# A change to a kernel

A Trainium2 kernel in raw Bass for eight cores. Each change is traced through the code before it is run; then its result is given, and at the end why.

## The inputs

From the reference program:

~~~python
D_MODEL = 1024
BATCH = 32
SEQ = 2048
DEPTH = 1
DEC_BATCH = 32
DEC_SEQ = 32
PAST_LEN = 4096
CHUNK = 64
D_MIX = D_MODEL
D_LRU = D_MIX // 2
D_CONV = D_MIX - D_LRU
LRU_HEADS = 8
LRU_HEAD_DIM = D_LRU // LRU_HEADS
LRU_CONV_W = 4
LRU_C = 8.0
CM_KERNEL = 31
D_FF = ((8 * D_MODEL // 3 + 127) // 128) * 128
N_MOD = 9
EPS = 1e-6
ADA_SCALE = 0.02
kernel_name = "hybrid_rglru_conformer_stream_step"
def setup_inputs(seed: int = 0) -> dict:
    key = jax.random.key(seed)
    ks = jax.random.split(key, 40)
    def nrm(k, shape, scale):
        return jax.random.normal(k, shape, jnp.float32) * scale
    def gain(k, shape):
        return 1.0 + 0.1 * jax.random.normal(k, shape, jnp.float32)
    u = jax.random.uniform(ks[21], (DEPTH, D_LRU), jnp.float32, minval=0.9, maxval=0.999)
    a_base = u ** (1.0 / LRU_C)
    lru_lambda = jnp.log(a_base) - jnp.log1p(-a_base)
    return {
        "x_prompt": nrm(ks[0], (BATCH, SEQ, D_MODEL), 1.0),
        "x_sample": nrm(ks[1], (DEC_BATCH, DEC_SEQ, D_MODEL), 1.0),
        "state_lru_h": nrm(ks[2], (DEPTH, DEC_BATCH, D_LRU), 0.5),
        "state_lru_conv": nrm(ks[3], (DEPTH, DEC_BATCH, LRU_CONV_W - 1, D_LRU), 1.0),
        "state_cm_conv": nrm(ks[4], (DEPTH, DEC_BATCH, CM_KERNEL - 1, D_CONV), 1.0),
        "c_prompt": nrm(ks[5], (BATCH, D_MODEL), 1.0),
        "c_sample": nrm(ks[6], (DEC_BATCH, D_MODEL), 1.0),
        "w_ada": nrm(ks[7], (DEPTH, D_MODEL, N_MOD * D_MODEL), ADA_SCALE),
        "b_ada": nrm(ks[8], (DEPTH, N_MOD * D_MODEL), 0.01),
        "ffn1_g": gain(ks[9], (DEPTH, D_MODEL)),
        "ffn1_wg": nrm(ks[10], (DEPTH, D_MODEL, D_FF), D_MODEL ** -0.5),
        "ffn1_wu": nrm(ks[11], (DEPTH, D_MODEL, D_FF), D_MODEL ** -0.5),
        "ffn1_wd": nrm(ks[12], (DEPTH, D_FF, D_MODEL), D_FF ** -0.5),
        "mix_g": gain(ks[13], (DEPTH, D_MODEL)),
        "w_in": nrm(ks[14], (DEPTH, D_MODEL, 2 * D_LRU + 2 * D_CONV), D_MODEL ** -0.5),
        "lru_conv_w": nrm(ks[15], (DEPTH, LRU_CONV_W, D_LRU), LRU_CONV_W ** -0.5),
        "lru_conv_b": nrm(ks[16], (DEPTH, D_LRU), 0.01),
        "lru_wa": nrm(ks[17], (DEPTH, LRU_HEADS, LRU_HEAD_DIM, LRU_HEAD_DIM), LRU_HEAD_DIM ** -0.5),
        "lru_ba": nrm(ks[18], (DEPTH, D_LRU), 0.01),
        "lru_wx": nrm(ks[19], (DEPTH, LRU_HEADS, LRU_HEAD_DIM, LRU_HEAD_DIM), LRU_HEAD_DIM ** -0.5),
        "lru_bx": nrm(ks[20], (DEPTH, D_LRU), 0.01),
        "lru_lambda": lru_lambda,
        "cm_dw_w": nrm(ks[22], (DEPTH, CM_KERNEL, D_CONV), CM_KERNEL ** -0.5),
        "cm_dw_b": nrm(ks[23], (DEPTH, D_CONV), 0.01),
        "cm_ln_g": gain(ks[24], (DEPTH, D_CONV)),
        "cm_ln_b": nrm(ks[25], (DEPTH, D_CONV), 0.01),
        "out_g_lru": gain(ks[26], (DEPTH, D_LRU)),
        "out_g_conv": gain(ks[27], (DEPTH, D_CONV)),
        "w_out": nrm(ks[28], (DEPTH, D_MIX, D_MODEL), D_MIX ** -0.5),
        "ffn2_g": gain(ks[29], (DEPTH, D_MODEL)),
        "ffn2_wg": nrm(ks[30], (DEPTH, D_MODEL, D_FF), D_MODEL ** -0.5),
        "ffn2_wu": nrm(ks[31], (DEPTH, D_MODEL, D_FF), D_MODEL ** -0.5),
        "ffn2_wd": nrm(ks[32], (DEPTH, D_FF, D_MODEL), D_FF ** -0.5),
        "final_g": gain(ks[33], (D_MODEL,)),
    }
~~~

## The kernel

This version passes the check below. Parts that the changes do not touch are left out, as marked.

~~~python
import contextlib
import numpy as np
import concourse.bass as bass
import concourse.mybir as mybir
from concourse.bass_utils import run_bass_kernel_spmd
F32 = mybir.dt.float32
BF16 = mybir.dt.bfloat16
AF = mybir.ActivationFunctionType
ALU = mybir.AluOpType
NCORES = 8
D = 1024
DFF = 2816
NJ = DFF // 128
DL = 512
SEQ = 2048
DSEQ = 32
NPT = 4 * SEQ
NST = 4 * DSEQ
NTOK = NPT + NST
NSEQ = 8
EPS = 1e-6
TINY = 1e-18
NT = 512
NTILE = 17
NRES = 14
NSLOT = 2 * NTILE - NRES
RING = 4
KINDS = [1, 0, 2, 4, 3, 5, 7, 6, 8]
SETS = dict(silu="silu_and_others", gelu="gelu_apprx_tanh_and_others", ln="natural_log_exp_and_others")
TAB = 9 * 8 + 3 * 8 + 8 + 4 * 44 + 4 * 16
def ntok(t):
    return NT if t < 15 else 384 if t == 15 else 256
def col0(t):
    return NT * t if t <= 15 else 8064
def segs(t):
    if t < 16:
        return [(min(t // 4, 3), 0, ntok(t), 0)]
    return [(3, 0, 128, 0)] + [(4 + i, 128 + 32 * i, 32, 1 + i) for i in range(4)]
def fresh(t):
    return t < 16 and t % 4 == 0
def ends(t):
    return t in (3, 7, 11, 16)
def cu_width(t):
    return 30 * len(segs(t)) + ntok(t)
def pass1(q):
    out = []
    for u in range(NJ):
        out.append(("gu", q, u))
        if q and u == 0:
            out.append(("xsplit", q - 1))
        if q and u == 1:
            out.append(("xstat", q - 1))
        if 3 <= u <= 17 and u % 2:
            out.append(("fs", q + 1, (u - 3) // 2))
        if 1 <= q <= 12 and u in (7, 13):
            out.append(("mods", 12 + 2 * (q - 1) + (u == 13)))
        if u == 19:
            out.append(("fsplit", q + 1))
        if u == 20:
            out.append(("fstat", q + 1))
    out += [("ln",), ("frs", q + 1)]
    if q == NRES - 1:
# ... lines 63 to 70 left out
def slot(s):
# ... lines 72 to 127 left out
    M = m0 is not None
# ... lines 129 to 160 left out
ORDER = []
# ... lines 162 to 167 left out
BANK = {}
XW = {}
SQ = {}
AD = {}
HL = {}
_bn = [0] * 8
_hlb = []
def _bank(b, *key):
    BANK[key] = (b, _bn[b])
    _bn[b] += 1
def _square(key, k):
    SQ[key] = len(SQ)
    if k:
        AD[key] = len(AD)
XSTORE = {}
_xst = [0, 0, 0]
HEAD = [("mods", u) for u in range(8)] + [("fs", 0, k) for k in range(8)] + [("fsplit", 0), ("fstat", 0)]
# ... lines 185 to 189 left out
    elif _k in ("zl", "zc"):
# ... lines 191 to 199 left out
    elif _k in ("fstat", "xstat", "x2stat"):
        _bank(4, _k, *_a)
    elif _k in ("lns", "lst"):
# ... lines 203 to 218 left out
XWORDER = sorted(XW, key=XW.get)
HLORDER = sorted(HL, key=HL.get)
SPLITS = [k for k in HLORDER if k[0] not in ("lns", "lst")]
def hl_bank(key):
    if key[0] in ("lns", "lst"):
        return BANK[key[0], 1, key[1]]
    return BANK[key]
class Own:
    def __init__(self, eng, sem):
        self.eng, self.sem, self.n = eng, sem, 0
    def step(self, ins):
        ins.then_inc(self.sem, 1)
        self.n += 1
        return self.n
    def wait(self, v=None):
        self.eng.wait_ge(self.sem, self.n if v is None else v)
def build_program():
# ... lines 236 to 238 left out
    def din(name, shape):
        return nc.dram_tensor(name, list(shape), F32, kind="ExternalInput").ap()
    def dout(name, shape):
        return nc.dram_tensor(name, list(shape), F32, kind="ExternalOutput").ap()
    def dint(name, shape, dt=F32):
        return nc.dram_tensor(name, list(shape), dt, kind="Internal").ap()
    def sem(name):
        return es.enter_context(nc.semaphore(name))
# ... lines 247 to 251 left out
    wgu = [din("wgu%d" % i, [NJ, 128, 2048]) for i in (1, 2)]
    wdd = [din("wdd%d" % i, [128, 8 * NJ * 128]) for i in (1, 2)]
    wind = din("wind", [128, 16 * 8 * 128])
    woutd = din("woutd", [128, 8 * 8 * 128])
    wabd = din("wabd", [128, 2 * 4 * 128])
    wcvd = din("wcvd", [128, 16 * 8 * 32])
# ... lines 258 to 264 left out
    WB = [dint("wb%d" % i, [33, 128, 2112], BF16)[:, :, 0:2048] for i in (1, 2)]
    winb = dint("winb", [8, 128, 2112], BF16)[:, :, 0:2048]
    woutb = dint("woutb", [4, 128, 2112], BF16)[:, :, 0:2048]
    wabb = dint("wabb", [128, 1088], BF16)[:, 0:1024]
    wcvb = dint("wcvb", [2, 128, 2112], BF16)[:, :, 0:2048]
    PS = [es.enter_context(nc.psum_tensor("ps%d" % i, [128, 512], F32)) for i in range(8)]
    def sb(name, shape, dt, off):
        return nc.alloc_sbuf_tensor_at(name, list(shape), dt, offset=base + off)
    def size(shape, dt):
        return int(np.prod(shape[1:])) * (2 if dt == BF16 else 4)
    class Lay:
        def __init__(self, off):
            self.off = off
        def __call__(self, name, shape, dt):
            o = self.off
            self.off += (size(shape, dt) + 31) & ~31
            assert base + self.off <= nc.sbuf_usable_end, (name, self.off)
            return sb(name, shape, dt, o)
    OV = 90112 + 45056
# ... lines 284 to 286 left out
    L = Lay(0)
# ... lines 288 to 296 left out
    MT = sb("MT", [128, 8, NT], BF16, o)
    iy = L("iy", [128, 4, NT], F32)
    gl = L("gl", [128, 4, NT], F32)
    v = L("v", [128, 4, NT], F32)
    R = L("R", [128, 4, 540], BF16)
    LX = L("LX", [128, 516], F32)
    CU = L("CU", [128, 544], BF16)
    yb = L("yb", [128, NT], BF16)
    rsM = L("rsM", [128, NT], F32)
    rsC = L("rsC", [128, NT], F32)
    tC = L("tC", [128, NT], F32)
    cmo = L("cmo", [128, 5, 30], F32)
    LCO = L("LCO", [128, 4, NSEQ, 3], F32)
    LHO = L("LHO", [128, 4, NSEQ], F32)
    assert L.off <= OV, L.off
    L = Lay(OV)
    hT = L("hT", [128, 8, NT], BF16)
    aT = L("aT", [128, NJ, NT], BF16)
    X = L("X", [128, 8, NT], F32)
# ... lines 316 to 320 left out
    cTf = sb("cTf", [128, 8, NSEQ], F32, o)
    sq = [L("sq%d" % i, [128, NT], F32) for i in range(2)]
    o = L.off
    S3 = L("S3", [128, NT], F32)
    rsB = L("rsB", [128, NT], F32)
    slab1 = sb("slab11", [128, 8, 256], BF16, o)
    rsA = L("rsA", [128, NT], F32)
    o = L.off
    hl = [L("hl%d" % i, [128, NT], BF16) for i in range(2)]
    cmh = sb("cmh", [128, 4, 120], F32, o)
    ones = L("ones", [128, 128], BF16)
    MOD = L("MOD", [128, 9, 8, NSEQ], F32)
    tab = L("tab", [128, TAB], F32)
    cT = L("cT", [128, 8, NSEQ], BF16)
    der = L("der", [128, 4, 4], F32)
    hst = L("hst", [128, 4, 5], F32)
    LXH = L("LXH", [128, 4, 15], F32)
    CUH = L("CUH", [128, 4, 150], BF16)
    zc = L("zc", [128, 32], F32)
    epsc = L("epsc", [128, 1], F32)
    onec = L("onec", [128, 1], F32)
    T = [tC, rsB]
# ... lines 343 to 347 left out
    def vs(c, i):
        return v5[:, c, i:i + 1]
    d_tab, d_c, d_cmh = sem("d_tab"), sem("d_c"), sem("d_cmh")
    d_slab0 = [sem("d_slab%d" % i) for i in range(11)]
    d_slab1 = sem("d_slab11")
    d_X = [sem("d_X%d" % i) for i in range(2)]
    d_wgu = [sem("d_wgu%d" % i) for i in range(NJ)]
    d_wd = [sem("d_wd%d" % i) for i in range(11)]
    d_copy = sem("d_copy")
    d_cast = [sem("d_cast%d" % i) for i in range(2)]
    d_w = [sem("d_w%d" % i) for i in range(RING)]
    d_mw = [sem("d_mw%d" % i) for i in range(4)]
    d_xw = [sem("d_xw%d" % i) for i in range(3)]
    d_xst = [sem("d_xst%d" % i) for i in range(3)]
    d_x2 = [sem("d_x2_%d" % i) for i in range(8)]
    d_y = [sem("d_y%d" % i) for i in range(8)]
    d_row, d_rsF = sem("d_row"), sem("d_rsF")
    d_R = [sem("d_R%d" % i) for i in range(4)]
    d_cmo, d_fin = sem("d_cmo"), sem("d_fin")
    s_cT, s_con, s_tab, s_der = sem("s_cT"), sem("s_con"), sem("s_tab"), sem("s_der")
    s_full = {b: sem("s_full%d" % b) for b in range(4, 8)}
    s_ev = {b: sem("s_ev%d" % b) for b in range(4, 8)}
    s_g, s_u, s_sg, s_at, s_wd, s_dn, s_dne = [sem("s_" + n) for n in ("g", "u", "sg", "at", "wd", "dn", "dne")]
    s_sq, s_add, s_vs, s_hl = sem("s_sq"), sem("s_add"), sem("s_vs"), sem("s_hl")
    s_rsA, s_h, s_rsF, s_fr = sem("s_rsA"), sem("s_h"), sem("s_rsF"), sem("s_fr")
    s_rsC, s_tr, s_a, s_am, s_be, s_b, s_sc, s_hs = [sem("s_" + n) for n in ("rsC", "tr", "a", "am", "be", "b", "sc", "hs")]
    s_gl, s_lo, s_lm, s_ln, s_cs, s_cv, s_yb, s_ix = [sem("s_" + n) for n in ("gl", "lo", "lm", "ln", "cs", "cv", "yb", "ix")]
    s_mt, s_l2, s_fin, s_y, s_cmo = sem("s_mt"), sem("s_l2"), sem("s_fin"), sem("s_y"), sem("s_cmo")
    s_act, s_dve, s_pool = sem("s_act"), sem("s_dve"), sem("s_pool")
    def MODS(n):
        return 4 * n
    def hl_ready(e, key):
        if key[0] == "lns":
            e.wait_ge(s_vs, 3 * key[1] + 3)
            e.wait_ge(s_add, AD["lnq", key[1], 3] + 1)
        elif key[0] == "lst":
            e.wait_ge(s_add, AD["csq", key[1], 3] + 1)
            e.wait_ge(s_add, AD["lsq", key[1], 3] + 1)
        else:
            e.wait_ge(s_hl, 2 * SPLITS.index(key) + 2)
    def hl_free(e, key):
        if HL[key]:
            b, n = hl_bank(HLORDER[HL[key] - 1])
            e.wait_ge(s_full[b], n + 1)
    def xw_ready(e, st):
        e.wait_ge(d_xw[XW[st] % 3], 16 * (XW[st] // 3 + 1))
    def x1_stored(e, t, n):
        i, c = XSTORE[t, n]
        e.wait_ge(d_xst[i], 16 * c)
    block = es.enter_context(nc.Block())
    @block.tensor
    def _(e):
        def take(b, *key):
            n = BANK[key][1]
            if n:
                e.wait_ge(s_ev[b], n)
            return PS[b]
        def piece(q, p):
            P = 33 * (q - NRES) + p
            e.wait_ge(d_w[P % RING], 16 * (P // RING + 1))
            return ring[P % RING]
# ... lines 409 to 451 left out
        def mods(u):
            P = take(7, "mods", u)
            if u < 11:
                sl = slab0[u]
                e.wait_ge(d_slab0[u], 16)
            elif u == 11:
                sl = slab0[0]
                e.wait_ge(d_slab0[0], 32)
            else:
                sl = slab1
                e.wait_ge(d_slab1, 16 * (u - 11))
            for c in range(2):
                for k in range(8):
                    ins = e.matmul(P[:, 8 * c:8 * c + 8], lhsT=sl[:, k, 128 * c:128 * c + 128], rhs=cT[:, k, :],
                                   start=(k == 0), stop=(k == 7))
            ins.then_inc(s_full[7], 1)
        def pair(key, t):
            nt = ntok(t)
            hl_ready(e, key)
            P = take(4, *key)
            e.matmul(P[:, 0:nt], lhsT=ones[:], rhs=hl[0][:, 0:nt], start=True, stop=False)
            e.matmul(P[:, 0:nt], lhsT=ones[:], rhs=hl[1][:, 0:nt], start=False, stop=True).then_inc(s_full[4], 1)
        def two(key):
            nt = ntok(key[1])
            hl_ready(e, key)
            for i in range(2):
                P = take(6 + i, key[0], i, key[1])
                e.matmul(P[:, 0:nt], lhsT=ones[:], rhs=hl[i][:, 0:nt], start=True, stop=True).then_inc(s_full[6 + i], 1)
        def zmm(b, name, i, t, c, col):
            nt = ntok(t)
            P = take(b, name, i, t, c)
            for k in range(8):
                ins = e.matmul(P[:, 0:nt], lhsT=Win[:, col, k, :], rhs=hTm[:, k, 0:nt], start=(k == 0), stop=(k == 7))
            ins.then_inc(s_full[b], 1)
        def cn(m, c):
            w = cu_width(m) - 30
            e.wait_ge(d_R[c], 256 * (m + 1))
            P = take(6, "cn", m, c)
            for k in range(8):
                for g in range(4):
                    ins = e.matmul(P[32 * g:32 * g + 32, 0:w], lhsT=Wcv[:, 4 * c + g, k, :], rhs=R[:, g, 4 * k:4 * k + w],
                                   start=(k == 0), stop=(k == 7))
            ins.then_inc(s_full[6], 1)
        def wo(m, n):
            nt = ntok(m)
            if n == 0:
                e.wait_ge(s_mt, 8 * m + 8)
            P = take(4 + n % 2, "wo", m, n)
            for k in range(8):
                ins = e.matmul(P[:, 0:nt], lhsT=Wout[:, n, k, :], rhs=MT[:, k, 0:nt], start=(k == 0), stop=(k == 7))
            ins.then_inc(s_full[4 + n % 2], 1)
        e.wait_ge(s_cT, 1)
        e.wait_ge(s_con, 1)
        for st in HEAD + ORDER:
# ... lines 506 to 534 left out
            elif k == "g":
                m, c = a
                if a == (0, 0):
                    e.wait_ge(d_mw[2], 16)
                e.wait_ge(s_yb, 4 * m + c + 1)
                for i in range(2):
                    P = take(4 + i, "g", i, m, c)
                    e.matmul(P[:, 0:ntok(m)], lhsT=Wab[:, i, c, :], rhs=yb[:, 0:ntok(m)],
                             start=True, stop=True).then_inc(s_full[4 + i], 1)
    @block.scalar
    def _(e):
        own = Own(e, s_act)
        def full(b, *key):
            e.wait_ge(s_full[b], BANK[key][1] + 1)
            return PS[b]
        def square(st, src, nt, S):
            if st[2] == 0:
                dst = S
            else:
                dst = sq[AD[st] % 2]
                if AD[st] >= 2:
                    e.wait_ge(s_add, AD[st] - 1)
            e.activation(out=dst[:, 0:nt], in_=src, func=AF.Square).then_inc(s_sq, 1)
        def split_done(key):
            e.wait_ge(s_hl, 2 * SPLITS.index(key) + 2)
        def root(dst, b, key, n, nt, done):
            P = full(b, *key)
            e.activation(out=dst[:, 0:nt], in_=P[:, 0:nt], func=AF.Ln, scale=1.0 / n, bias=epsc[:, 0:1]).then_inc(s_ev[b], 1)
            e.wait_ge(s_ev[b], BANK[key][1] + 1)
            e.activation(out=dst[:, 0:nt], in_=dst[:, 0:nt], func=AF.Exp, scale=-0.5).then_inc(done, 1)
        e.wait_ge(d_c, 16)
        e.activation(out=cT[:], in_=cTf[:], func=AF.Silu).then_inc(s_cT, 1)
        e.wait_ge(d_tab, 16)
        e.wait_ge(s_con, 1)
        nc.scalar.preload_act_table_set(SETS["ln"])
        own.step(e.activation(out=der[:, :, 2], in_=v5[:, :, 7], func=AF.Exp, scale=-1.0))
        own.wait()
        e.activation(out=der[:, :, 2], in_=der[:, :, 2], func=AF.Ln, bias=onec[:, 0:1]).then_inc(s_der, 1)
        for st in HEAD + [("ln",), ("frs", 0), ("silu",)] + ORDER:
            k, a = st[0], st[1:]
            if k in SETS:
                nc.scalar.preload_act_table_set(SETS[k])
            elif k == "gu":
# ... lines 578 to 580 left out
                if J >= 2:
                    e.wait_ge(s_at, J - 1)
                e.activation(out=sg[J % 2][:, 0:nt], in_=PS[2 * (u % 2)][:, 0:nt], func=AF.Silu).then_inc(s_sg, 1)
            elif k == "fs":
                t, c = a
# ... lines 586 to 618 left out
            elif k == "x2s":
                m, n = a
                nt, c0 = ntok(m), col0(m)
                e.wait_ge(s_ev[4 + n % 2], BANK["wo", m, n][1] + 1)
                if n == 0:
                    e.wait_ge(s_add, AD["csq", m, 3] + 1)
# ... lines 625 to 666 left out
            elif k == "lsq":
                m, c = a
                e.wait_ge(s_lo, 4 * m + c + 1)
                if c == 0:
                    e.wait_ge(s_add, AD["lnq", m, 3] + 1)
                square(st, tr[:, c, 0:ntok(m)], ntok(m), S3)
            elif k == "lnq":
                m, c = a
                e.wait_ge(s_ev[6], BANK["cn", m, c][1] + 1)
                if c == 0 and m:
                    e.wait_ge(s_add, AD["lsq", m - 1, 3] + 1)
                square(st, v[:, c, 0:ntok(m)], ntok(m), S3)
            elif k == "zl":
                t, c = a
                nt = ntok(t)
                P = full(4, "zl", 0, t, c)
                if t or c:
                    e.wait_ge(s_cv, 4 * t + c)
                for (s, c0, n, h) in segs(t):
                    o = c0 + 3 * h
# ... lines 687 to 690 left out
                P = full(5, "zl", 1, t, c)
                if t:
                    e.wait_ge(s_lo, 4 * (t - 1) + c + 1)
                e.activation(out=gl[:, c, 0:nt], in_=P[:, 0:nt], func=AF.Copy).then_inc(s_ev[5], 1)
            elif k == "zc":
                m, c = a
                P = full(6, "zc", 0, m, c)
# ... lines 698 to 700 left out
                if m and c == 0:
                    e.wait_ge(s_b, 4 * m)
                e.activation(out=tC[:, 0:ntok(m)], in_=P[:, 0:ntok(m)], func=AF.Tanh, scale=0.5).then_inc(s_ev[6], 1)
            elif k == "cn":
                m, c = a
                P = full(6, "cn", m, c)
# ... lines 707 to 712 left out
            elif k == "yb":
                m, c = a
                e.wait_ge(s_cv, 4 * m + c + 1)
                if m or c:
                    b, n = BANK["g", 1, *((m, c - 1) if c else (m - 1, 3))]
                    e.wait_ge(s_full[b], n + 1)
                e.activation(out=yb[:, 0:ntok(m)], in_=iy[:, c, 0:ntok(m)], func=AF.Copy).then_inc(s_yb, 1)
            elif k == "g":
                m, c = a
                nt = ntok(m)
                P = full(4, "g", 0, m, c)
                if c == 0:
                    e.wait_ge(s_der, 4)
                    if m:
                        e.wait_ge(s_full[5], BANK["wo", m - 1, 7][1] + 1)
                e.activation(out=tr[:, c, 0:nt], in_=P[:, 0:nt], func=AF.Tanh, scale=0.5, bias=der[:, c, 0:1]).then_inc(s_ev[4], 1)
                P = full(5, "g", 1, m, c)
                e.activation(out=P[:, 0:nt], in_=P[:, 0:nt], func=AF.Tanh, scale=0.5, bias=der[:, c, 1:2]).then_inc(s_ix, 1)
            elif k == "xstat" and a[0] >= NTILE:
                t = a[0] - NTILE
                if t:
                    e.wait_ge(s_y, 8 * t)
                root(rsB, 4, st, D, ntok(t), s_fin)
            elif k == "l2":
# ... lines 737 to 740 left out
    def _(e):
        own = Own(e, s_dve)
        def full(b, *key):
            e.wait_ge(s_full[b], BANK[key][1] + 1)
            return PS[b]
        def split(st, S, key, nt, last):
            e.wait_ge(s_add, AD[last] + 1)
            hl_free(e, key)
            i = 2 * SPLITS.index(key)
            e.tensor_copy(out=hl[0][:, 0:nt], in_=S[:, 0:nt]).then_inc(s_hl, 1)
            e.wait_ge(s_hl, i + 1)
            e.tensor_tensor(out=hl[1][:, 0:nt], in0=S[:, 0:nt], in1=hl[0][:, 0:nt], op=ALU.subtract).then_inc(s_hl, 1)
        def modulated(dst, src, rs, k, t, A, B, done):
            for (s, c0, n, h) in segs(t):
                ins = e.scalar_tensor_tensor(out=src[:, c0:c0 + n], in0=src[:, c0:c0 + n], scalar=MOD[:, A, k, s:s + 1],
                                             in1=rs[:, c0:c0 + n], op0=ALU.mult, op1=ALU.mult)
            own.step(ins)
            own.wait()
            for (s, c0, n, h) in segs(t):
                ins = e.tensor_scalar(out=dst[:, k, c0:c0 + n], in0=src[:, c0:c0 + n], scalar1=MOD[:, B, k, s:s + 1],
                                      scalar2=None, op0=ALU.add)
            ins.then_inc(done, 1)
        def mods(u):
            kd, qt = KINDS[u // 4], u % 4
            P = full(7, "mods", u)
            for c in range(2):
                C = 2 * qt + c
# ... lines 768 to 776 left out
        def mods_done(n):
            e.wait_ge(s_ev[7], 4 * n)
# ... lines 779 to 791 left out
        e.wait_ge(d_cmh, 16)
        e.tensor_scalar(out=CUH[:, :, 30:150], in0=cmh[:], scalar1=2.0, scalar2=None, op0=ALU.mult).then_inc(s_der, 1)
        e.wait_ge(s_der, 3)
        e.tensor_scalar(out=der[:, :, 3], in0=der[:, :, 2], scalar1=-4.0, scalar2=None, op0=ALU.mult).then_inc(s_der, 1)
        for st in HEAD + [("fh", 0, c) for c in range(8)] + ORDER:
# ... lines 797 to 828 left out
            elif k == "front":
                t, c = a
                if c == 0:
                    e.wait_ge(s_rsF, t + 1)
                    mods_done(5)
                    if t:
                        b, n = BANK["zc", 1, t - 1, 3]
                        e.wait_ge(s_full[b], n + 1)
                xw_ready(e, st)
                modulated(hTm, xw[XW[st] % 3], rsF, c, t, 4, 3, s_fr)
            elif k == "dn":
                q, n = a
                t = q % NTILE
                P = PS[n % 4]
# ... lines 843 to 854 left out
            elif k == "xstat" and a[0] < NTILE:
                t = a[0]
                P = full(4, *st)
# ... lines 858 to 861 left out
            elif k == "lnv":
                m, nt = a[0], ntok(a[0])
                P = full(6, "lns", 0, m)
                e.tensor_scalar(out=rsM[:, 0:nt], in0=P[:, 0:nt], scalar1=1.0 / DL, scalar2=None, op0=ALU.mult).then_inc(s_ev[6], 1)
                e.wait_ge(s_ev[6], BANK["lns", 0, m][1] + 1)
                own.step(e.tensor_tensor(out=rsC[:, 0:nt], in0=rsM[:, 0:nt], in1=rsM[:, 0:nt], op=ALU.mult))
                own.wait()
                P = full(7, "lns", 1, m)
                e.scalar_tensor_tensor(out=rsC[:, 0:nt], in0=P[:, 0:nt], scalar=1.0 / DL, in1=rsC[:, 0:nt],
                                       op0=ALU.mult, op1=ALU.subtract).then_inc(s_ev[7], 1)
            elif k == "asM":
                m, c = a
                nt = ntok(m)
                e.wait_ge(s_a, 4 * m + c + 1)
                if c >= 2:
                    e.wait_ge(s_b, 4 * m + c - 1)
                own.step(e.scalar_tensor_tensor(out=T[c % 2][:, 0:nt], in0=tr[:, c, 0:nt], scalar=-0.25, in1=tr[:, c, 0:nt],
                                                op0=ALU.mult, op1=ALU.mult))
                own.wait()
                e.tensor_scalar(out=T[c % 2][:, 0:nt], in0=T[c % 2][:, 0:nt], scalar1=0.25, scalar2=TINY,
                                op0=ALU.add, op1=ALU.max).then_inc(s_am, 1)
            elif k == "scan":
                m, c = a
# ... lines 885 to 896 left out
            elif k == "lnm":
                m, c = a
                nt = ntok(m)
                e.wait_ge(s_lm, 4 * m + c + 1)
                e.wait_ge(s_rsC, m + 1)
                e.tensor_tensor(out=v[:, c, 0:nt], in0=v[:, c, 0:nt], in1=rsC[:, 0:nt], op=ALU.mult).then_inc(s_ln, 1)
            elif k == "cv4":
                t, c = a
                e.wait_ge(s_ev[4], BANK["zl", 0, t, c][1] + 1)
                for (s, c0, n, h) in segs(t):
                    o = c0 + 3 * h
# ... lines 908 to 910 left out
                for i in range(4):
# ... lines 912 to 919 left out
                    if i < 3:
                        own.step(ins)
                        own.wait()
                ins.then_inc(s_cv, 1)
            elif k == "zc":
                m, c = a
                I = 4 * m + c
                if I:
                    pm, pc = (m, c - 1) if c else (m - 1, 3)
                    e.wait_ge(d_R[pc], 256 * (pm + 1))
                for (s, c0, n, h) in segs(m):
                    o = c0 + 30 * h
                    if fresh(m):
                        e.tensor_copy(out=CU[:, 0:30], in_=zc[:, 0:30])
                    else:
                        e.tensor_copy(out=CU[:, o:o + 30], in_=CUH[:, c, 30 * h:30 * h + 30])
                if I == 0:
                    e.memset(CU[:, 542:544], 0.0)
                e.wait_ge(s_ev[6], BANK["zc", 0, m, c][1] + 1)
                P = full(7, "zc", 1, m, c)
                if ends(m):
# ... lines 941 to 952 left out
                if ends(m):
                    nh = len(segs(m))
                    own.wait()
                    e.tensor_scalar(out=cmo[:, 0:nh, :], in0=cmo[:, 0:nh, :], scalar1=0.5, scalar2=None,
                                    op0=ALU.mult).then_inc(s_cmo, 1)
                e.wait_ge(s_ev[7], BANK["zc", 1, m, c][1] + 1)
                (s, c0, n, h) = segs(m)[0]
                own.step(e.tensor_copy(out=CUH[:, c, 0:30], in_=CU[:, n:n + 30]))
                own.wait()
            elif k == "g":
                m, c = a
                nt = ntok(m)
                P = PS[5]
                e.wait_ge(s_ix, 4 * m + c + 1)
                e.wait_ge(s_yb, 4 * m + c + 1)
                e.scalar_tensor_tensor(out=iy[:, c, 0:nt], in0=P[:, 0:nt], scalar=1.0, in1=iy[:, c, 0:nt],
                                       op0=ALU.add, op1=ALU.mult).then_inc(s_ev[5], 1)
            elif k == "mtl":
                m, c = a
                nt = ntok(m)
                e.wait_ge(s_l2, 2 * m + 1)
                e.wait_ge(s_mt, 8 * m + c)
                e.scalar_tensor_tensor(out=MT[:, c, 0:nt], in0=tr[:, c, 0:nt], scalar=vs(c, 42), in1=rsM[:, 0:nt],
                                       op0=ALU.mult, op1=ALU.mult).then_inc(s_mt, 1)
            elif k == "mtc":
                m, c = a
# ... lines 979 to 981 left out
                e.scalar_tensor_tensor(out=MT[:, 4 + c, 0:nt], in0=v[:, c, 0:nt], scalar=vs(c, 43), in1=rsC[:, 0:nt],
                                       op0=ALU.mult, op1=ALU.mult).then_inc(s_mt, 1)
            elif k == "wo":
                m, n = a
                P = full(4 + n % 2, "wo", m, n)
# ... lines 987 to 999 left out
            elif k == "y":
# ... lines 1001 to 1003 left out
                e.scalar_tensor_tensor(out=X[:, c, 0:nt], in0=X[:, c, 0:nt], scalar=fg[:, c:c + 1], in1=rsB[:, 0:nt],
                                       op0=ALU.mult, op1=ALU.mult).then_inc(s_y, 1)
    @block.gpsimd
    def _(e):
        def add(st, S, nt, out=None):
            e.wait_ge(s_sq, SQ[st] + 1)
            if AD[st]:
                e.wait_ge(s_add, AD[st])
            out = S if out is None else out
            e.tensor_tensor(out=out[:, 0:nt], in0=S[:, 0:nt], in1=sq[AD[st] % 2][:, 0:nt], op=ALU.add).then_inc(s_add, 1)
        def slab(u):
            kd, qt = KINDS[u // 4], u % 4
            if u < 11:
                sl, d = slab0[u], d_slab0[u]
            elif u == 11:
                sl, d = slab0[0], d_slab0[0]
                e.wait_ge(s_full[7], BANK["mods", 0][1] + 1)
            else:
                sl, d = slab1, d_slab1
                if u > 12:
                    e.wait_ge(s_full[7], BANK["mods", u - 1][1] + 1)
            e.dma_start(out=sl[:], in_=wad[kd, qt].rearrange("p (k n) -> p k n", k=8)).then_inc(d, 16)
        def cast(i):
            if i < 22:
                e.dma_start(out=WB[1][i], in_=wgu[1][i]).then_inc(d_cast[1], 16)
            elif i < 33:
                j = i - 22
                e.dma_start(out=WB[1][i], in_=wdd[1][:, 2048 * j:2048 * j + 2048]).then_inc(d_cast[1], 16)
            elif i < 41:
                j = i - 33
                e.dma_start(out=winb[j], in_=wind[:, 2048 * j:2048 * j + 2048]).then_inc(d_cast[0], 16)
            elif i < 45:
                j = i - 41
                e.dma_start(out=woutb[j], in_=woutd[:, 2048 * j:2048 * j + 2048]).then_inc(d_cast[0], 16)
            elif i < 47:
                j = i - 45
                e.dma_start(out=wcvb[j], in_=wcvd[:, 2048 * j:2048 * j + 2048]).then_inc(d_cast[0], 16)
            else:
                e.dma_start(out=wabb, in_=wabd).then_inc(d_cast[0], 16)
        for u in range(8):
            slab(u)
        for u in range(4):
            e.dma_start(out=Wgu1[:, u], in_=wgu[0][u].rearrange("p (a k n) -> p a k n", a=2, k=8)).then_inc(d_wgu[u], 16)
        for u in range(8, 11):
            slab(u)
        for u in range(4, NJ):
            if u == 6:
                slab(11)
            e.dma_start(out=Wgu1[:, u], in_=wgu[0][u].rearrange("p (a k n) -> p a k n", a=2, k=8)).then_inc(d_wgu[u], 16)
        for c in range(1, 8):
            add(("fs", 0, c), S1, NT)
        for i in range(11):
            if i == 0:
                e.wait_ge(s_full[7], BANK["mods", 11][1] + 1)
            e.dma_start(out=Wd1[:, 16 * i:16 * i + 16],
                        in_=wdd[0][:, 2048 * i:2048 * i + 2048].rearrange("p (b n) -> p b n", b=16)).then_inc(d_wd[i], 16)
        ncast = 0
        for st in ORDER:
            k, a = st[0], st[1:]
            if k == "gu":
                q, u = a
                if u == 9 and 1 <= q <= 12:
                    slab(12 + 2 * (q - 1) + 1)
                if q < 12 and u == 21:
                    slab(12 + 2 * q)
                if 1 <= q < 13 and u in (2, 8, 14, 18) and ncast < 48:
                    cast((ncast + 33) % 48)
                    ncast += 1
            elif k in ("fs", "dn", "x2s") and a[1]:
                add(st, S2 if k == "dn" else S1, ntok(a[0] % NTILE))
            elif k == "lnq" and a[1]:
                m, c = a
                nt = ntok(m)
                i = 3 * m + c - 1
# ... lines 1078 to 1086 left out
                e.tensor_tensor(out=dst[:, 0:nt], in0=v[:, 0, 0:nt] if c == 1 else rsM[:, 0:nt], in1=v[:, c, 0:nt],
                                op=ALU.add).then_inc(s_vs, 1)
                add(st, S3, nt, hl[1] if c == 3 else None)
            elif k in ("csq", "lsq") and a[1]:
                if a[1] == 3:
                    hl_free(e, ("lst", a[0]))
                add(st, S1 if k == "csq" else S3, ntok(a[0]), hl[k == "csq"] if a[1] == 3 else None)
            elif k == "b":
                m, c = a
                nt = ntok(m)
                e.wait_ge(s_be, 4 * m + c + 1)
                e.wait_ge(s_ev[5], BANK["g", 1, m, c][1] + 1)
                e.tensor_tensor(out=iy[:, c, 0:nt], in0=iy[:, c, 0:nt], in1=T[c % 2][:, 0:nt], op=ALU.mult).then_inc(s_b, 1)
            elif k == "lnm":
                m, c = a
                nt = ntok(m)
                e.wait_ge(s_rsC, m + 1)
                e.tensor_tensor(out=v[:, c, 0:nt], in0=v[:, c, 0:nt], in1=rsM[:, 0:nt], op=ALU.subtract).then_inc(s_lm, 1)
            elif k == "lo":
                m, c = a
                nt = ntok(m)
                e.wait_ge(s_hs, 4 * m + c + 1)
                e.wait_ge(s_gl, 4 * m + c + 1)
                e.tensor_tensor(out=tr[:, c, 0:nt], in0=tr[:, c, 0:nt], in1=gl[:, c, 0:nt], op=ALU.mult).then_inc(s_lo, 1)
    @block.sync
    def _(e):
        def loadX(t):
            nt, c0 = ntok(t), col0(t)
            if t:
                e.wait_ge(s_h, 8 * t)
            for c in range(8):
                e.dma_start(out=X[:, c, 0:nt], in_=xT[:, c, c0:c0 + nt]).then_inc(d_X[c // 4], 16)
        def load_xw(i):
            if i >= len(XWORDER):
                return
            if i >= 3:
                k, t, n = XWORDER[i - 3]
                if k == "dn" and t < NTILE:
                    e.wait_ge(s_sq, SQ[k, t, n] + 1)
                    x1_stored(e, t, n)
                elif k == "dn":
                    e.wait_ge(s_dne, 8 * t + n + 1)
                elif k == "wo":
                    b, c = BANK[k, t, n]
                    e.wait_ge(s_ev[b], c + 1)
                else:
                    e.wait_ge(s_fr, 8 * t + n + 1)
            k, t, n = XWORDER[i]
            if k == "dn" and t < NTILE:
                src = xT
            elif k == "dn":
                src = x2
                e.wait_ge(d_x2[n], 16 * (t - NTILE + 1))
            else:
                src = x1
                x1_stored(e, t, n)
            nt, c0 = ntok(t % NTILE), col0(t % NTILE)
            e.dma_start(out=xw[i % 3][:, 0:nt], in_=src[:, n, c0:c0 + nt]).then_inc(d_xw[i % 3], 16)
        def load_piece(P):
            q, p = NRES + P // 33, P % 33
            if q >= 2 * NTILE:
                return
            if P >= RING:
                oq, op = NRES + (P - RING) // 33, (P - RING) % 33
                if op < NJ:
                    e.wait_ge(s_u, NJ * oq + op + 1)
                elif op < 32:
                    e.wait_ge(s_wd, 10 * (oq - NRES) + op - NJ + 1)
                else:
                    e.wait_ge(s_dn, 8 * oq + 8)
            else:
                e.wait_ge(s_u, NJ * NRES)
            if P == 0:
                e.wait_ge(d_copy, 16 * 33)
            if P == 33 * (NTILE - NRES):
                e.wait_ge(d_cast[1], 16 * 33)
            e.dma_start(out=ring[P % RING][:], in_=WB[0 if q < NTILE else 1][p]).then_inc(d_w[P % RING], 16)
        def copy_w(i):
            if i < NJ:
                e.dma_start(out=WB[0][i], in_=Wgu1[:, i].rearrange("p a k n -> p (a k n)")).then_inc(d_copy, 16)
            else:
                j = i - NJ
                e.dma_start(out=WB[0][i], in_=Wd1[:, 16 * j:16 * j + 16].rearrange("p b n -> p (b n)")).then_inc(d_copy, 16)
        def load_rsF(t):
            nt, c0 = ntok(t), col0(t)
            e.wait_ge(d_row, 16 * (t + 1))
            if t:
                e.wait_ge(s_fr, 8 * t)
            else:
                e.wait_ge(s_u, NJ * NRES)
            e.dma_start(out=rsF[:, 0:nt], in_=rsd[0, c0:c0 + nt].partition_broadcast(128)).then_inc(d_rsF, 16)
        e.dma_start(out=cTf[:], in_=cTd.rearrange("p (k s) -> p k s", k=8)).then_inc(d_c, 16)
# ... lines 1179 to 1185 left out
        for st in ORDER:
# ... lines 1187 to 1193 left out
                        for i in range(NJ):
                            e.wait_ge(d_wgu[i], 16)
                        for i in range(11):
                            e.wait_ge(d_wd[i], 16)
                    copy_w(ncopy)
                    ncopy += 1
            elif k == "dn":
                q, n = a
                if q == NRES - 1 and n == 0:
                    for P in range(RING - 1):
                        load_piece(P)
                    load_rsF(0)
                if q >= NRES:
                    for p in range((NJ * n + 15) // 16, (NJ * n + NJ - 1) // 16 + 1):
                        load_piece(33 * (q - NRES) + NJ + p + RING - 1)
                load_xw(XW[st] + 2)
                if q == NRES - 1 and n == 1:
                    e.wait_ge(d_cast[0], 16 * 15)
                    for i in range(8):
                        e.dma_start(out=Win[:, 2 * i:2 * i + 2],
                                    in_=winb[i].rearrange("p (m k n) -> p m k n", m=2, k=8)).then_inc(d_mw[0], 16)
                    for i in range(2):
                        e.dma_start(out=Wcv[:, 8 * i:8 * i + 8],
                                    in_=wcvb[i].rearrange("p (m k n) -> p m k n", m=8, k=8)).then_inc(d_mw[1], 16)
                    e.dma_start(out=Wab[:], in_=wabb.rearrange("p (a c n) -> p a c n", a=2, c=4)).then_inc(d_mw[2], 16)
                    for i in range(4):
                        e.dma_start(out=Wout[:, 2 * i:2 * i + 2],
                                    in_=woutb[i].rearrange("p (m k n) -> p m k n", m=2, k=8)).then_inc(d_mw[3], 16)
                if n == 7 and q + 2 < NTILE:
                    loadX(q + 2)
# ... lines 1224 to 1241 left out
            elif k == "zc":
# ... lines 1243 to 1245 left out
                e.wait_ge(s_ev[b], n + 1)
                if m or c:
                    b, n = BANK["cn", *((m, c - 1) if c else (m - 1, 3))]
                    e.wait_ge(s_full[b], n + 1)
                for i in range(4):
                    for g in range(4):
                        e.dma_start(out=R[32 * i:32 * i + 32, g, 0:w], in_=CU[32 * g:32 * g + 32, i:i + w]).then_inc(d_R[c], 16)
                if ends(m):
                    i = (3, 7, 11, 16).index(m)
                    nh = len(segs(m))
                    s = segs(m)[0][0]
                    e.wait_ge(s_cmo, 4 * i + c + 1)
                    e.dma_start(out=o_cm[:, c, s:s + nh, :], in_=cmo[:, 0:nh, :]).then_inc(d_cmo, 16)
        e.wait_ge(s_cv, 4 * NTILE)
        e.wait_ge(s_hs, 4 * NTILE)
        e.dma_start(out=o_lc, in_=LCO[:].rearrange("p c s r -> p (c s r)")).then_inc(d_fin, 16)
# ... lines 1262 to 1270 left out
    def gu(g, u):
        a = np.stack([f(g)[0].reshape(8, 128, NJ, 128), f(u)[0].reshape(8, 128, NJ, 128)])
        return np.ascontiguousarray(a.transpose(3, 2, 0, 1, 4)).reshape(NJ, 128, 2048)
    def down(w):
        return np.ascontiguousarray(f(w)[0].reshape(NJ, 128, 8, 128).transpose(1, 2, 0, 3)).reshape(128, 8 * NJ * 128)
    def chan(a):
        r = a.shape[0]
        return np.ascontiguousarray(a.reshape(r, 4, 128).transpose(2, 1, 0)).reshape(128, 4 * r)
    def chan8(a):
        r = a.shape[0]
        return np.ascontiguousarray(a.reshape(r, 8, 128).transpose(2, 0, 1)).reshape(128, 8 * r)
# ... lines 1282 to 1300 left out
        wind=np.ascontiguousarray(f(inp['w_in'])[0].reshape(8, 128, 16, 128).transpose(1, 2, 0, 3)).reshape(128, 16384),
        woutd=np.ascontiguousarray(f(inp['w_out'])[0].reshape(8, 128, 8, 128).transpose(1, 2, 0, 3)).reshape(128, 8192),
        wabd=wab.reshape(128, 1024), wcvd=wcv.reshape(128, 4096),
# ... lines 1304 to 1314 left out
    cs = f(inp['c_sample'])
# ... lines 1316 to 1324 left out
        cv = np.concatenate([cp[s], cs[s]], axis=0)
# ... lines 1326 to 1328 left out
def kernel(**inputs):
# ... lines 1330 to 1332 left out
    R = res.results
    def back(r, name, n):
        return r[name].reshape(128, 4, NSEQ, n).transpose(2, 3, 1, 0).reshape(NSEQ, n, DL)
# ... lines 1336 to 1346 left out
~~~

## The check

Each version is built for the chip and then run in the instruction-level simulator with its race detector on. The run must end, and the outputs must be finite and agree with the reference within bounds. A version can fail by a data race, a semaphore race, a deadlock, NaN or inf, wrong values, a read of memory that it has not written, or a refusal by the build. The simulator fills memory that was never written with NaN and refuses most reads of bytes that still belong to an earlier tile. The race detector takes semaphore waits and drains, with what follows from them, as order. Queue order serves between TensorE's matmuls and transposes, except in the row-tile case below; on another engine it does not order a compute instruction's write after an earlier compute instruction's read, whatever the distance. It also counts as data races, when nothing orders them, two engines on one PSUM bank and 32-partition quadrant, reads included; two matmuls from different row tiles of one tiling mode into one bank and quadrant; and two Pool instructions in which different Q7 cores both read or both write the same 16 partitions, the cores being counted from each operand's start partition. A wait on an engine's compute instruction covers its earlier compute instructions. Most reads of SBUF or PSUM bytes last written under another tensor's name are refused, padding included.

## Change 1, to the kernel above

~~~diff
--- before.py
+++ after.py
@@ -52,8 +52,10 @@
             out.append(("xstat", q - 1))
         if 3 <= u <= 17 and u % 2:
             out.append(("fs", q + 1, (u - 3) // 2))
-        if 1 <= q <= 12 and u in (7, 13):
-            out.append(("mods", 12 + 2 * (q - 1) + (u == 13)))
+        if 1 <= q <= 12 and u in (3, 7):
+            out.append(("mods", 12 + 2 * (q - 1) + (u == 7)))
+        if 1 <= q <= 12 and u in (9, 12, 16, 20):
+            out.append(("cast", 4 * (q - 1) + (9, 12, 16, 20).index(u)))
         if u == 19:
             out.append(("fsplit", q + 1))
         if u == 20:
@@ -324,6 +326,7 @@
     S3 = L("S3", [128, NT], F32)
     rsB = L("rsB", [128, NT], F32)
     slab1 = sb("slab11", [128, 8, 256], BF16, o)
+    stage = sb("stage", [128, 2048], BF16, o)
     rsA = L("rsA", [128, NT], F32)
     o = L.off
     hl = [L("hl%d" % i, [128, NT], BF16) for i in range(2)]
@@ -354,7 +357,7 @@
     d_wgu = [sem("d_wgu%d" % i) for i in range(NJ)]
     d_wd = [sem("d_wd%d" % i) for i in range(11)]
     d_copy = sem("d_copy")
-    d_cast = [sem("d_cast%d" % i) for i in range(2)]
+    d_stage = sem("d_stage")
     d_w = [sem("d_w%d" % i) for i in range(RING)]
     d_mw = [sem("d_mw%d" % i) for i in range(4)]
     d_xw = [sem("d_xw%d" % i) for i in range(3)]
@@ -362,7 +365,7 @@
     d_x2 = [sem("d_x2_%d" % i) for i in range(8)]
     d_y = [sem("d_y%d" % i) for i in range(8)]
     d_row, d_rsF = sem("d_row"), sem("d_rsF")
-    d_R = [sem("d_R%d" % i) for i in range(4)]
+    d_R = [[sem("d_R%d_%d" % (i, j)) for i in range(4)] for j in range(2)]
     d_cmo, d_fin = sem("d_cmo"), sem("d_fin")
     s_cT, s_con, s_tab, s_der = sem("s_cT"), sem("s_con"), sem("s_tab"), sem("s_der")
     s_full = {b: sem("s_full%d" % b) for b in range(4, 8)}
@@ -371,7 +374,7 @@
     s_sq, s_add, s_vs, s_hl = sem("s_sq"), sem("s_add"), sem("s_vs"), sem("s_hl")
     s_rsA, s_h, s_rsF, s_fr = sem("s_rsA"), sem("s_h"), sem("s_rsF"), sem("s_fr")
     s_rsC, s_tr, s_a, s_am, s_be, s_b, s_sc, s_hs = [sem("s_" + n) for n in ("rsC", "tr", "a", "am", "be", "b", "sc", "hs")]
-    s_gl, s_lo, s_lm, s_ln, s_cs, s_cv, s_yb, s_ix = [sem("s_" + n) for n in ("gl", "lo", "lm", "ln", "cs", "cv", "yb", "ix")]
+    s_gl, s_lo, s_lm, s_ln, s_cs, s_cv, s_yb, s_iy = [sem("s_" + n) for n in ("gl", "lo", "lm", "ln", "cs", "cv", "yb", "iy")]
     s_mt, s_l2, s_fin, s_y, s_cmo = sem("s_mt"), sem("s_l2"), sem("s_fin"), sem("s_y"), sem("s_cmo")
     s_act, s_dve, s_pool = sem("s_act"), sem("s_dve"), sem("s_pool")
     def MODS(n):
@@ -459,7 +462,7 @@
                 e.wait_ge(d_slab0[0], 32)
             else:
                 sl = slab1
-                e.wait_ge(d_slab1, 16 * (u - 11))
+                e.wait_ge(d_slab1, 16 * (6 * ((u - 12) // 2) + u % 2 + 1))
             for c in range(2):
                 for k in range(8):
                     ins = e.matmul(P[:, 8 * c:8 * c + 8], lhsT=sl[:, k, 128 * c:128 * c + 128], rhs=cT[:, k, :],
@@ -485,7 +488,7 @@
             ins.then_inc(s_full[b], 1)
         def cn(m, c):
             w = cu_width(m) - 30
-            e.wait_ge(d_R[c], 256 * (m + 1))
+            e.wait_ge(d_R[m % 2][c], 256 * (m // 2 + 1))
             P = take(6, "cn", m, c)
             for k in range(8):
                 for g in range(4):
@@ -562,6 +565,7 @@
             e.activation(out=dst[:, 0:nt], in_=P[:, 0:nt], func=AF.Ln, scale=1.0 / n, bias=epsc[:, 0:1]).then_inc(s_ev[b], 1)
             e.wait_ge(s_ev[b], BANK[key][1] + 1)
             e.activation(out=dst[:, 0:nt], in_=dst[:, 0:nt], func=AF.Exp, scale=-0.5).then_inc(done, 1)
+        nc.scalar.preload_act_table_set(SETS["silu"])
         e.wait_ge(d_c, 16)
         e.activation(out=cT[:], in_=cTf[:], func=AF.Silu).then_inc(s_cT, 1)
         e.wait_ge(d_tab, 16)
@@ -727,7 +731,11 @@
                         e.wait_ge(s_full[5], BANK["wo", m - 1, 7][1] + 1)
                 e.activation(out=tr[:, c, 0:nt], in_=P[:, 0:nt], func=AF.Tanh, scale=0.5, bias=der[:, c, 0:1]).then_inc(s_ev[4], 1)
                 P = full(5, "g", 1, m, c)
-                e.activation(out=P[:, 0:nt], in_=P[:, 0:nt], func=AF.Tanh, scale=0.5, bias=der[:, c, 1:2]).then_inc(s_ix, 1)
+                if m or c:
+                    e.wait_ge(s_iy, 4 * m + c)
+                if c == 0:
+                    e.wait_ge(s_ev[7], BANK["zc", 1, m, 3][1] + 1)
+                e.activation(out=tC[:, 0:nt], in_=P[:, 0:nt], func=AF.Tanh, scale=0.5, bias=der[:, c, 1:2]).then_inc(s_ev[5], 1)
             elif k == "xstat" and a[0] >= NTILE:
                 t = a[0] - NTILE
                 if t:
@@ -875,6 +883,8 @@
                 e.wait_ge(s_a, 4 * m + c + 1)
                 if c >= 2:
                     e.wait_ge(s_b, 4 * m + c - 1)
+                else:
+                    e.wait_ge(s_iy, 4 * m + 4)
                 own.step(e.scalar_tensor_tensor(out=T[c % 2][:, 0:nt], in0=tr[:, c, 0:nt], scalar=-0.25, in1=tr[:, c, 0:nt],
                                                 op0=ALU.mult, op1=ALU.mult))
                 own.wait()
@@ -926,7 +936,7 @@
                 I = 4 * m + c
                 if I:
                     pm, pc = (m, c - 1) if c else (m - 1, 3)
-                    e.wait_ge(d_R[pc], 256 * (pm + 1))
+                    e.wait_ge(d_R[pm % 2][pc], 256 * (pm // 2 + 1))
                 for (s, c0, n, h) in segs(m):
                     o = c0 + 30 * h
                     if fresh(m):
@@ -962,11 +972,10 @@
             elif k == "g":
                 m, c = a
                 nt = ntok(m)
-                P = PS[5]
-                e.wait_ge(s_ix, 4 * m + c + 1)
+                e.wait_ge(s_ev[5], BANK["g", 1, m, c][1] + 1)
                 e.wait_ge(s_yb, 4 * m + c + 1)
-                e.scalar_tensor_tensor(out=iy[:, c, 0:nt], in0=P[:, 0:nt], scalar=1.0, in1=iy[:, c, 0:nt],
-                                       op0=ALU.add, op1=ALU.mult).then_inc(s_ev[5], 1)
+                e.scalar_tensor_tensor(out=iy[:, c, 0:nt], in0=tC[:, 0:nt], scalar=1.0, in1=iy[:, c, 0:nt],
+                                       op0=ALU.add, op1=ALU.mult).then_inc(s_iy, 1)
             elif k == "mtl":
                 m, c = a
                 nt = ntok(m)
@@ -1023,23 +1032,26 @@
                 if u > 12:
                     e.wait_ge(s_full[7], BANK["mods", u - 1][1] + 1)
             e.dma_start(out=sl[:], in_=wad[kd, qt].rearrange("p (k n) -> p k n", k=8)).then_inc(d, 16)
-        def cast(i):
+        def cast(n):
+            i = (n + 33) % 48
+            if n % 4 == 0:
+                e.wait_ge(s_full[7], BANK["mods", 13 + 2 * (n // 4)][1] + 1)
+            else:
+                e.wait_ge(d_stage, 16 * n)
             if i < 22:
-                e.dma_start(out=WB[1][i], in_=wgu[1][i]).then_inc(d_cast[1], 16)
+                src = wgu[1][i]
             elif i < 33:
-                j = i - 22
-                e.dma_start(out=WB[1][i], in_=wdd[1][:, 2048 * j:2048 * j + 2048]).then_inc(d_cast[1], 16)
+                src = wdd[1][:, 2048 * (i - 22):2048 * (i - 21)]
             elif i < 41:
-                j = i - 33
-                e.dma_start(out=winb[j], in_=wind[:, 2048 * j:2048 * j + 2048]).then_inc(d_cast[0], 16)
+                src = wind[:, 2048 * (i - 33):2048 * (i - 32)]
             elif i < 45:
-                j = i - 41
-                e.dma_start(out=woutb[j], in_=woutd[:, 2048 * j:2048 * j + 2048]).then_inc(d_cast[0], 16)
+                src = woutd[:, 2048 * (i - 41):2048 * (i - 40)]
             elif i < 47:
-                j = i - 45
-                e.dma_start(out=wcvb[j], in_=wcvd[:, 2048 * j:2048 * j + 2048]).then_inc(d_cast[0], 16)
+                src = wcvd[:, 2048 * (i - 45):2048 * (i - 44)]
             else:
-                e.dma_start(out=wabb, in_=wabd).then_inc(d_cast[0], 16)
+                src = wabd
+            w = src.shape[-1]
+            e.dma_start(out=stage[:, 0:w], in_=src).then_inc(d_slab1, 16)
         for u in range(8):
             slab(u)
         for u in range(4):
@@ -1057,18 +1069,18 @@
                 e.wait_ge(s_full[7], BANK["mods", 11][1] + 1)
             e.dma_start(out=Wd1[:, 16 * i:16 * i + 16],
                         in_=wdd[0][:, 2048 * i:2048 * i + 2048].rearrange("p (b n) -> p b n", b=16)).then_inc(d_wd[i], 16)
-        ncast = 0
         for st in ORDER:
             k, a = st[0], st[1:]
             if k == "gu":
                 q, u = a
-                if u == 9 and 1 <= q <= 12:
+                if u == 4 and 1 <= q <= 12:
                     slab(12 + 2 * (q - 1) + 1)
-                if q < 12 and u == 21:
-                    slab(12 + 2 * q)
-                if 1 <= q < 13 and u in (2, 8, 14, 18) and ncast < 48:
-                    cast((ncast + 33) % 48)
-                    ncast += 1
+                if u == 0 and 1 <= q <= 12:
+                    if q > 1:
+                        e.wait_ge(d_stage, 16 * 4 * (q - 1))
+                    slab(12 + 2 * (q - 1))
+            elif k == "cast":
+                cast(*a)
             elif k in ("fs", "dn", "x2s") and a[1]:
                 add(st, S2 if k == "dn" else S1, ntok(a[0] % NTILE))
             elif k == "lnq" and a[1]:
@@ -1095,7 +1107,7 @@
                 m, c = a
                 nt = ntok(m)
                 e.wait_ge(s_be, 4 * m + c + 1)
-                e.wait_ge(s_ev[5], BANK["g", 1, m, c][1] + 1)
+                e.wait_ge(s_iy, 4 * m + c + 1)
                 e.tensor_tensor(out=iy[:, c, 0:nt], in0=iy[:, c, 0:nt], in1=T[c % 2][:, 0:nt], op=ALU.mult).then_inc(s_b, 1)
             elif k == "lnm":
                 m, c = a
@@ -1158,8 +1170,6 @@
                 e.wait_ge(s_u, NJ * NRES)
             if P == 0:
                 e.wait_ge(d_copy, 16 * 33)
-            if P == 33 * (NTILE - NRES):
-                e.wait_ge(d_cast[1], 16 * 33)
             e.dma_start(out=ring[P % RING][:], in_=WB[0 if q < NTILE else 1][p]).then_inc(d_w[P % RING], 16)
         def copy_w(i):
             if i < NJ:
@@ -1197,6 +1207,13 @@
                             e.wait_ge(d_wd[i], 16)
                     copy_w(ncopy)
                     ncopy += 1
+            elif k == "cast":
+                n = a[0]
+                i = (n + 33) % 48
+                dst = (WB[1][i] if i < 33 else winb[i - 33] if i < 41 else woutb[i - 41] if i < 45 else
+                       wcvb[i - 45] if i < 47 else wabb)
+                e.wait_ge(d_slab1, 16 * (6 * (n // 4) + n % 4 + 3))
+                e.dma_start(out=dst, in_=stage[:, 0:dst.shape[-1]]).then_inc(d_stage, 16)
             elif k == "dn":
                 q, n = a
                 if q == NRES - 1 and n == 0:
@@ -1208,7 +1225,7 @@
                         load_piece(33 * (q - NRES) + NJ + p + RING - 1)
                 load_xw(XW[st] + 2)
                 if q == NRES - 1 and n == 1:
-                    e.wait_ge(d_cast[0], 16 * 15)
+                    e.wait_ge(d_stage, 16 * 48)
                     for i in range(8):
                         e.dma_start(out=Win[:, 2 * i:2 * i + 2],
                                     in_=winb[i].rearrange("p (m k n) -> p m k n", m=2, k=8)).then_inc(d_mw[0], 16)
@@ -1249,7 +1266,7 @@
                     e.wait_ge(s_full[b], n + 1)
                 for i in range(4):
                     for g in range(4):
-                        e.dma_start(out=R[32 * i:32 * i + 32, g, 0:w], in_=CU[32 * g:32 * g + 32, i:i + w]).then_inc(d_R[c], 16)
+                        e.dma_start(out=R[32 * i:32 * i + 32, g, 0:w], in_=CU[32 * g:32 * g + 32, i:i + w]).then_inc(d_R[m % 2][c], 16)
                 if ends(m):
                     i = (3, 7, 11, 16).index(m)
                     nh = len(segs(m))
~~~

### Trace

1. Hunks in order.
- `pass1`: mods steps move from u 7, 13 to u 3, 7. New steps `("cast", n)` come at u 9, 12, 16, 20 for q 1..12, so n = 0..47.
- `stage` [128, 2048] BF16 is placed at the offset of `slab1`, over `S3` and `rsB`.
- `d_cast` (two) goes and `d_stage` comes. `d_R` becomes 2 x 4. `s_ix` becomes `s_iy`.
- TensorE: new threshold on `d_slab1`, new index on `d_R`.
- ScalarE: a silu table preload at the start. Step `g` writes `tC` instead of bank 5 in place, with two new waits, and now increments `s_ev[5]`.
- VectorE: `asM` gains a wait on `s_iy`. `zc` uses the new `d_R`. `g` reads `tC` and increments `s_iy`.
- Pool: `cast` loads into `stage`, incrementing `d_slab1`. Slabs are issued at u 0 and u 4. `b` waits on `s_iy`.
- Sync: one `d_cast` wait goes. A `cast` branch stores `stage` to DRAM. The `d_mw` loads wait `d_stage >= 768`. The R copies increment the new `d_R`.

2. Does the shared `d_slab1` give each wait its own DMA? Pool order for q=1 is slab(12), slab(13), cast 0, 1, 2, 3, with completions at 16, 32, 48, 64, 80, 96. TensorE waits `16 * (6 * ((u - 12) // 2) + u % 2 + 1)`: 16 for u=12, 32 for u=13. Sync waits `16 * (6 * (n // 4) + n % 4 + 3)`: 48 for n=0, 96 for n=3. At q=2, slab(14) completes at 112, and the wait is 16·7 = 112. At q=12, slab(35) is 16·68 on both sides, and cast 47 is 16·(66+6) = 1152 = 16·72. The counts agree.

3. The Trainium skill's DMA page warns that two DMAs in flight on one semaphore can fill each other's count. Can that happen here? slab(13) waits `s_full[7]` of mods 12, whose matmuls waited 16. cast(0) waits `s_full[7]` of mods 13, which waited 32. cast(1) waits `d_stage >= 16`; that store was issued only after `d_slab1 >= 48`. slab(14) waits `d_stage >= 64`, so cast 3 had landed and been stored. One DMA at a time is in flight on `d_slab1`. On `d_stage`, store n needs load n, and load n needs `d_stage >= 16n`, either directly or for n%4 = 0 through the slab wait at u=0. Only one store is in flight. Both semaphores are unambiguous.

4. Are the shared bytes protected? `slab1` is 8·256·2 = 4096 bytes, `stage` is 2048·2 = 4096, and `S3` plus `rsB` is 2·2048. Load into `stage` after the matmul read: `BANK["mods", 13 + 2 * (n // 4)]`. Next load after the store's read: `d_stage, 16 * n`. Slab after the last store: `d_stage, 16 * 4 * (q - 1)`. Every slab rewrites all of `slab1` before it is read under that name. n=14 gives i=47, w=1024, and the store takes `dst.shape[-1]` = 1024, so nothing outside the load is read. The extent is not larger than before.

5. `S3` and `rsB` come after. The printed writers of `S3` are `lnq` and `lsq`, in the second phase, and `rsB` is first written by `asM` with c=1 as `T[1]`. Sync waits `d_stage, 16 * 48` before issuing the Win, Wcv and Wab loads. The TensorE step `g` at (0, 0) waits `d_mw[2]`, and `asM` lies behind it through ScalarE. `lnq` waits the evacuation of `cn`. The first TensorE waits on the other `d_mw` are on lines left out, but `cn` also waits `d_R`, whose data comes from products with Win. Both tensors are written over 0:nt, with nt=512 for m=0, before use.

6. Is the removed `d_cast[1]` wait at P=99 needed? WB[1] stores all count in `d_stage`. Sync waits 768 at q=13, n=1; P=99 belongs to q=17 and is issued later by the same sequencer. The earlier pieces P 0..2 at n=0 read WB[0], guarded by `d_copy`. The four mixer arrays are loaded behind the same 768. All 48 stores have landed there.

7. Can the new Pool-sync handshake cycle? At q: slab at u=0, mods at u=3, slab at u=4 (waiting mods of u=3), mods at u=7, cast at u=9 (waiting mods of u=7). Later casts wait a store at an earlier step. Sync meets each cast step after the Pool issued it. The u=0 wait at q=2 needs stores of q=1, ending at u=20. Sync's printed waits in `dn` of q, such as `s_h` for `loadX(q+2)` and the `x1` stores, concern work that needs no cast of q+1. Every wait points backward in `ORDER`. The dispatch chains with printed heads skip an unknown step; the middle of some is left out.

8. Legality: the FP32-to-BF16 load is issued by Pool, which the Trainium skill's DMA page requires for casts; the sync store is BF16 to BF16. The shapes are [128, 2048] on both sides.

9. `d_R` by parity: m=0 gives [0] at 256, m=1 gives [1] at 256, m=16 gives [0] at 256·9 = 2304, and 9 even m exist. `cn`, VectorE `zc` and the copies use the same index. VectorE's (m, 0) waits [(m-1)%2][3] at 256·((m-1)//2+1), which is the same count. It closes. The printed list has about 145 semaphores, net 3 more than before.

10. Does moving `s_ev[5]` to ScalarE break bank 5? `g` used one increment from VectorE and now uses one from ScalarE, so the BANK numbering holds. VectorE's `g` no longer touches bank 5, so the next `take(5, ...)` has only ScalarE's read to clear. `b` used the old increment to know that `iy` was multiplied; it now waits `s_iy, 4 * m + c + 1`, from the instruction that writes `iy`. VectorE still waits `s_yb` before overwriting `iy`.

11. `tC` is now shared by `zc`, `g` and `T[0]`. For g(0,0), `zc` reads of `tC` on VectorE end by `s_ev[7]` of zc(0,3), and that wait is present. g(0,1) waits `s_iy >= 1`, g(0,3) waits 3, g(1,0) waits 4. `asM` c=0 waits `s_iy, 4 * m + 4`, so its write follows all four reads; c=2 waits `s_b, 4 * m + 1`, b(m,0)'s read. zc(m+1,0) on ScalarE waits `s_b, 4 * m + 4`, and each `b` waited `s_iy`. zc(m,0) comes before g(m,0), so the T[0] readers of m-1 are covered too. The write of `tC` is complete before VectorE reads, by `s_ev[5]`. The data accesses are all ordered.

12. Could those waits hang? They need zc(m,3) ahead of g(m,0) on ScalarE, and g(m,3) ahead of asM(m,0) on VectorE. The schedule in `slot` is left out. The old code already let asM(m,0) write `tC` after `zc` reads with no cross wait beyond VectorE's own, which fits all `zc` coming before `asM`. The position of `g` against `zc` is not shown, so this stays a risk and not a fault.

13. The silu preload precedes the Silu activation and is followed by the ln preload as before. The values for `g` are the same tanh, then (x+1)·iy, now through FP32 SBUF instead of FP32 PSUM. No numerical change appears.

14. Weighing: no printed line gives a race, a miscount or a stale read. The riskiest new access is ScalarE's `g` write into `tC`, closed by `s_iy, 4 * m + c` and `s_ev[7]` of zc(m,3). The remaining doubt is a deadlock if the unseen slot order puts `g` before zc(m,3). A pass is forecast.

Verdict before the run: it passes the check (chance of passing: 82 in 100).

### Result

The version passed the check. It also gave the right result on a Trainium2 chip.

## Why change 1 passed

A near version failed with a data race:

~~~text
RaceCondition: Single-core race (core 0)
WRITE(tC_77) without proper synchronization with prior op READ(tC_77) which is DVE instruction #929, but this WRITE is only synchronized with DVE instructions through #927.
Prior Instruction I-37436 : DVE TensorScalarPtr out=[dt.bfloat16@CU_73_set+30:[[544, 128], [1, 512]]] in=[dt.float32@tC_77_set:[[512, 128], [1, 512]], 1, dt.float32@ps7_set:[[512, 128], [1, 512]]] op0=AluOpType.add reverse0=False op1=AluOpType.mult reverse1=False apply_transpose=False is_tensor_scalar_addr=False is_scalar_tensor_tensor=True is_tensor_tensor_scan=False negate_second_output=False  update:S[s_ev7]++1
[cut]
~~~

From that version to this one:

~~~diff
--- before.py
+++ after.py
@@ -734,4 +734,6 @@
                 if m or c:
                     e.wait_ge(s_iy, 4 * m + c)
+                if c == 0:
+                    e.wait_ge(s_ev[7], BANK["zc", 1, m, 3][1] + 1)
                 e.activation(out=tC[:, 0:nt], in_=P[:, 0:nt], func=AF.Tanh, scale=0.5, bias=der[:, c, 1:2]).then_inc(s_ev[5], 1)
             elif k == "xstat" and a[0] >= NTILE:
~~~

`tC` now has more users. ScalarE's `zc` writes it, and VectorE's `zc` reads it into `CU` along with bank 7 and increments `s_ev[7]`. ScalarE's `g` then writes it, VectorE's `g` reads it, and `asM` rewrites it as `T[0]`.

The easiest place to break is ScalarE's first `g` write of each m. `e.wait_ge(s_iy, 4 * m + c)` covers VectorE only up to an earlier `g`, not its `zc` reads of the same m, and at m = 0, c = 0 it is not issued. The line that holds it is `e.wait_ge(s_ev[7], BANK["zc", 1, m, 3][1] + 1)`, which by the check's rule also covers VectorE's earlier instructions.

The near version lacks exactly that wait. Its message gives the prior read as DVE #929, with output `CU_73`, inputs `tC_77` and `ps7`, and update `s_ev7`. That is VectorE's `zc`. The printed part of the message does not show the writing instruction. The added wait stands just before ScalarE's `g` write with c = 0 and is all that differs between the two versions, so that is the write ordered only through #927. The kernel before change 1 was not exposed to this, because its `g` wrote the Tanh back into bank 5 and left `tC` alone.

The other users are also ordered. `g` with c > 0 waits for the preceding read through `s_iy`, `asM` with c < 2 waits `s_iy, 4 * m + 4`, and c = 2 waits `s_b, 4 * m + 1`.

The race rule comes from the check and the message. The near version on a chip: not run.

The trace in hindsight. The forecast was right. Step 11 decided it: it took VectorE's `zc` reads of `tC` as the hazard for the first `g` write and named the `s_ev[7]` wait that the near version lacks. Step 14 picked the same access as the riskiest. Step 8 overstates one thing: the shapes are [128, 2048] for 47 of the 48 casts, but cast 14 moves [128, 1024], as step 4 had said. The recounts hold: cast 47 meets 1152 on `d_slab1`, and `d_R` reaches 2304 at m = 16.

Step 12 rested on the left-out schedule in `slot`, and part of step 7 on left-out dispatch lines. The pass settles both deadlock doubts for the simulator, and the separate correct chip run completed as well.

To carry over. When an engine's result moves from PSUM into a buffer that an earlier stage also uses, check that the first write of each round waits for the earlier stage's last reader on the other engine, not only for the new stage's own reader.
